# A change to a kernel

A Trainium2 kernel in raw Bass for eight cores. Each change is traced through the code before it is run; then its result is given, and at the end why.

## The inputs

From the reference program:

~~~python
D_MODEL = 1024
BATCH = 1
SEQ = 512
DEPTH = 1
N_META = 16
MLA_HEADS = 8
QK_NOPE_DIM = 128
QK_ROPE_DIM = 64
V_HEAD_DIM = 128
Q_LORA_RANK = 384
KV_LORA_RANK = 256
ROPE_THETA = 10000.0
Q_BLOCK = 128
SOFTMAX_SCALE = (QK_NOPE_DIM + QK_ROPE_DIM) ** -0.5
D_ATTN = MLA_HEADS * V_HEAD_DIM
SSM_HEADS = 16
SSM_HEAD_DIM = 64
SSM_GROUPS = 2
HEADS_PER_GROUP = SSM_HEADS // SSM_GROUPS
SSM_STATE = 128
SSM_CONV = 4
CHUNK = 128
D_SSM = SSM_HEADS * SSM_HEAD_DIM
D_XBC = D_SSM + 2 * SSM_GROUPS * SSM_STATE
D_MIX = D_ATTN + D_SSM
D_FF = 2816
FFN_CONV = 3
EPS = 1e-6
IN_SPLITS = (Q_LORA_RANK, KV_LORA_RANK, QK_ROPE_DIM, D_SSM, D_XBC, SSM_HEADS)
D_IN = sum(IN_SPLITS)
kernel_name = 'hymba_mla_ssd_convffn_layer'
_drawn_inputs = setup_inputs
def setup_inputs(seed: int = 0) -> dict:
    key = jax.random.key(seed)
    ks = jax.random.split(key, 26)
    f32 = jnp.float32
    def nrm(k, shape, scale):
        return scale * jax.random.normal(k, shape, f32)
    def gain(k, n):
        return 1.0 + 0.05 * jax.random.normal(k, (DEPTH, n), f32)
    dt0 = jnp.exp(jax.random.uniform(ks[17], (DEPTH, SSM_HEADS), f32, math.log(1e-3), math.log(1e-1)))
    return {
        'x': nrm(ks[0], (BATCH, SEQ, D_MODEL), 1.0),
        'meta_tokens': nrm(ks[1], (N_META, D_MODEL), 1.0),
        'norm_mix_pre': gain(ks[2], D_MODEL),
        'norm_mix_post': gain(ks[3], D_MODEL),
        'norm_ffn_pre': gain(ks[4], D_MODEL),
        'norm_ffn_post': gain(ks[5], D_MODEL),
        'w_in': nrm(ks[6], (DEPTH, D_MODEL, D_IN), D_MODEL ** -0.5),
        'q_a_norm': gain(ks[7], Q_LORA_RANK),
        'w_uq': nrm(ks[8], (DEPTH, Q_LORA_RANK, MLA_HEADS, QK_NOPE_DIM + QK_ROPE_DIM), Q_LORA_RANK ** -0.5),
        'kv_a_norm': gain(ks[9], KV_LORA_RANK),
        'w_ukv': nrm(ks[10], (DEPTH, KV_LORA_RANK, MLA_HEADS, QK_NOPE_DIM + V_HEAD_DIM), KV_LORA_RANK ** -0.5),
        'attn_out_norm': gain(ks[11], D_ATTN),
        'ssm_conv_w': nrm(ks[12], (DEPTH, SSM_CONV, D_XBC), SSM_CONV ** -0.5),
        'ssm_conv_b': nrm(ks[13], (DEPTH, D_XBC), 0.02),
        'ssm_dt_bias': dt0 + jnp.log(-jnp.expm1(-dt0)),
        'ssm_A_log': jnp.log(jax.random.uniform(ks[14], (DEPTH, SSM_HEADS), f32, 1.0, 16.0)),
        'ssm_D': 1.0 + 0.1 * jax.random.normal(ks[15], (DEPTH, SSM_HEADS), f32),
        'ssm_norm': gain(ks[16], D_SSM),
        'w_out': nrm(ks[18], (DEPTH, D_MIX, D_MODEL), D_MIX ** -0.5),
        'w_up': nrm(ks[19], (DEPTH, D_MODEL, 2 * D_FF), D_MODEL ** -0.5),
        'ffn_conv_w': nrm(ks[20], (DEPTH, FFN_CONV, 2 * D_FF), FFN_CONV ** -0.5),
        'ffn_conv_b': nrm(ks[21], (DEPTH, 2 * D_FF), 0.02),
        'w_down': nrm(ks[22], (DEPTH, D_FF, D_MODEL), D_FF ** -0.5),
    }
def setup_inputs(seed=0):
    import zlib
    import numpy as np
    out = dict(_drawn_inputs(seed))
    spreads = {}
    factors = {'ssm_conv_b': 3.247, 'ffn_conv_b': 3.312}
    for name, (base, spread) in spreads.items():
        noise = np.random.default_rng([zlib.crc32(name.encode()), seed]).standard_normal(out[name].shape)
        drawn = base * np.exp(spread * noise) if base else spread * noise
        out[name] = __import__('jax').numpy.asarray(drawn.astype(out[name].dtype))
    for name, factor in factors.items():
        out[name] = (out[name] * factor).astype(out[name].dtype)
    return out
~~~

## The kernel

This version passes the check below. Parts that the changes do not touch are left out, as marked.

~~~python
from contextlib import ExitStack
import concourse.bass as bass
import numpy as np
from concourse import mybir
F32 = mybir.dt.float32
F32R = mybir.dt.float32r
BF16 = mybir.dt.bfloat16
ALU = mybir.AluOpType
ACT = mybir.ActivationFunctionType
AX = mybir.AxisListType
P = 128
BANK = 512
CORES = 8
D, SEQ, META = 1024, 512, 16
TOK = META + SEQ
OWN = SEQ // CORES
HALO = 2
WIN = OWN + HALO
W0 = TOK - WIN
HALF = TOK // 2
KD = D // P
HEADS, NOPE, ROPE, DV = 8, 128, 64, 128
R_Q, R_KV = 384, 256
KQ, KKV = R_Q // P, R_KV // P
SCALE = float(NOPE + ROPE) ** -0.5
SH, SP, GROUPS, STATE, TAPS = 16, 64, 2, 128, 4
D_SSM = SH * SP
XT = D_SSM // P
HG = SH // GROUPS
GC = HG * SP
CT = XT + 2 * GROUPS
PAST = 4
KEYT = PAST + 1
D_FF, FTAPS = 2816, 3
KF = D_FF // P
CF = 2 * KF
UPC = KF // 2
ROWS = HEADS * WIN
RT = 5
RW = 106
CWIN = 70
EPS = 1e-6
NEG = -1e30
V_PRE = 0
V_QA = V_PRE + KD
V_KVA = V_QA + KQ
V_ATT = V_KVA + KKV
V_SN = V_ATT + HEADS
V_FF = V_SN + XT
V_CW = V_FF + KD
V_CB = V_CW + TAPS * CT
V_FW = V_CB + CT
V_FB = V_FW + FTAPS * CF
V_DTB = V_FB + CF
V_AL = V_DTB + 1
V_VALID = V_AL + 1
NV = V_VALID + PAST
STREAM = (
# ... lines 59 to 67 left out
    + [(f"xs{m}", D, True) for m in range(XT)]
    + [(f"out{k}", D, True) for k in range(2 * KD)]
    + [(f"up{i}", D, True) for i in range(4 * UPC)]
    + [(f"dn{j}", D, True) for j in range(KF)]
)
AT = {name: i for i, (name, _, _) in enumerate(STREAM)}
SPLITS = [name for name, _, split in STREAM if split]
SPLIT_AT = {name: j for j, name in enumerate(SPLITS)}
SLOTS = 9
PARTS = 7
EXTRA = 8
MORE = 5
FFN = AT["up0"]
POOL_ACT = 8
X2_BANKS = (6, 7, 0, 1)
PIECES = ((0, 0, 512), (1, 512, 768), (5, 768, 1024))
POOL_UPPER = ("up5", "up7")
LAST = 4
LEAD = 4
def slot_at(i):
    if i < FFN:
        return i % SLOTS
    if i < FFN + EXTRA:
        return SLOTS + i - FFN
    turn = (i - FFN - EXTRA) % (SLOTS + EXTRA)
    return (FFN + turn) % SLOTS if turn < SLOTS else turn
def part_at(j):
    first = SPLIT_AT["up0"]
    if j < first:
        return j % PARTS
    turn = (j - first) % (PARTS + MORE)
    return PARTS + turn if turn < MORE else (first + turn - MORE) % PARTS
def before(place, i):
    return [b for b in range(i) if place(b) == place(i)]
def on_pool(j):
    name = SPLITS[j]
    if name.startswith("dn"):
        i = j - SPLIT_AT["dn0"]
        return i in (0, 1, 2, 5, 7, 8, 10, 11, 12, 15, 19)
    if name.startswith("up"):
        return int(name[2:]) % 2 == 1
    return name.startswith("xs") or (j > SPLIT_AT["z0"] and (j % 3 == 2 if name[0] in "zo" else j % 2 == 1))
def ffn_plan(c, i):
    return SPLIT_AT["up0"] + 4 * c + PARTS + min(c, 4) + i
def ahead(last, lead):
    last = min(last, len(SPLITS) - 1)
    return max(j for j in range(len(SPLITS)) if j <= last or AT[SPLITS[j]] <= AT[SPLITS[last]] + lead)
def upper_count(j):
    return sum(SPLITS[i] not in POOL_UPPER for i in range(j + 1))
def lower_count(j):
    return sum(on_pool(i) == on_pool(j) for i in range(j + 1))
def layer(nc, x_t, x_win, weights, vectors, skip, gains, cos, sin, rope_win, score_mask, y_t):
    with ExitStack() as ctx:
        def sem(name):
            return ctx.enter_context(nc.semaphore(name))
        top = [(nc.sbuf_base + 63) // 64 * 64]
        def size(shape, dt):
            n = 4 if dt != BF16 else 2
            for s in shape[1:]:
                n *= s
            return n
        def fixed(name, shape, dt=F32):
            t = nc.alloc_sbuf_tensor_at(name, shape, dt, offset=top[0])
            top[0] += (size(shape, dt) + 63) // 64 * 64
            return t
        TB = 4 * TOK
# ... lines 134 to 139 left out
        after = fixed("after", [P, P])
# ... lines 141 to 175 left out
        POOL = 28
        def at(name, shape, off, dt=F32):
            assert off * TB + size(shape, dt) <= POOL * TB, name
            return nc.alloc_sbuf_tensor_at(name, shape, dt, offset=pool0 + int(off * TB))
# ... lines 180 to 226 left out
        ssm_t = at("ssm_t", [P, XT, WIN], 5)
        ssm_hi = at("ssm_hi", [P, XT, WIN], 6, F32R)
        ssm_lo = at("ssm_lo", [P, XT, WIN], 7, F32R)
        gain_b = at("gain_post_and_last", [WIN, 2, D], 8)
        off = [o_x]
        def late(name, shape, dt=F32):
            t = nc.alloc_sbuf_tensor_at(name, shape, dt, offset=off[0])
            off[0] += (size(shape, dt) + 63) // 64 * 64
            assert off[0] <= o_x_end
            return t
        act2 = late("act_parts", [P, KF, 2 * OWN], F32R)
        x2t = late("x2_t", [P, KD, WIN])
        x2hi = late("x2_hi", [P, KD, WIN], F32R)
        x2lo = late("x2_lo", [P, KD, WIN], F32R)
# ... lines 241 to 243 left out
        cv = [late(f"ffn_conv_{i}", [P, 4, OWN]) for i in range(2)]
        mix_n = at("mix_n", [WIN, D], 0)
        junk = at("junk", [WIN, D], 2)
        th = [at(f"ffn_tanh_{i}", [P, 2, OWN], 4 + i / 2) for i in range(2)]
        act_f = [at(f"act_{i}", [P, 2, OWN], 5 + i / 2) for i in range(2)]
        y_sum = at("y_sum", [OWN, D], 6)
        fold = at("fold", [OWN, D], 0)
        y_out = at("y_out", [OWN, D], 4)
        ring0 = top[0]
        assert ring0 + SLOTS * 4 * D <= nc.sbuf_usable_end, (ring0, nc.sbuf_usable_end)
# ... lines 254 to 261 left out
        ps = ctx.enter_context(nc.psum_tensor("ps", [P, 8, BANK], F32))
        s_x = [sem(f"x_landed_{k}") for k in range(KD)]
        s_vec, s_tab, s_xw, s_gain, s_h1_own, s_out = (
            sem(n) for n in ("vectors_landed", "tables_landed", "x_window_landed", "gains_landed", "h1_own_landed",
                             "out_written"))
        s_land = [sem(f"block_landed_{i}") for i in range(SLOTS + EXTRA)]
        s_used = sem("block_multiplied")
# ... lines 269 to 306 left out
        s_ydiag, s_yo, s_yg, s_yn, s_yt, s_ytc, s_shi, s_slo = (
            sem(n) for n in ("y_diag", "y_off_scaled", "y_gated", "y_normed", "y_turned",
                             "ssm_t", "ssm_hi", "ssm_lo"))
        s_mix, s_mixsq, s_mixb, s_down, s_ysq2, s_yb = (
            sem(n) for n in ("mix_half_done", "mix_squared", "mix_bias", "down_piece_done", "y_piece_squared", "y_bias"))
        s_rpost, s_h1, s_rff, s_h1t, s_x2, s_x2hi, s_x2lo = (
            sem(n) for n in ("rstd_post", "h1_ready", "rstd_ffn", "h1_turned", "x2_t", "x2_hi",
                             "x2_lo"))
        s_uc, s_ut, s_fconv, s_fth, s_actf, s_acthi, s_actlo = (
            sem(n) for n in ("u_copied", "u_turned", "ffn_conv", "ffn_tanh", "act_ready", "act_hi", "act_lo"))
        s_vtap = sem("value_tap")
        s_fold, s_ysum, s_rlast, s_y = (
            sem(n) for n in ("fold_copied", "y_summed", "rstd_last", "y_out_ready"))
        def slot_of(name):
            return slot_at(AT[name]), len(before(slot_at, AT[name]))
        def landed(name):
            slot, n = slot_of(name)
            return s_land[slot], 16 * (n + 1)
        def used(name):
            return s_used, AT[name] + 1
        def block_of(name):
            return ring[slot_of(name)[0]][:, 0:STREAM[AT[name]][1]]
        def lower_of(name):
            return wlo[slot_of(name)[0]][:, 0:STREAM[AT[name]][1]]
        def pair(b, r=P, w=HALF):
            return ps[0:r, 2 * b:2 * b + 2, 0:w]
        def two(ap):
            return ap.rearrange("p (a b) -> p a b", a=2)
        def rows(r):
            return min(RW, ROWS - RW * r)
        def key_rows(t):
            return P if t < PAST else TOK - PAST * P
        WHOLE = ((0, HALF), (HALF, TOK))
        TILES = [("kd", 80, WHOLE), ("kv0", P, WHOLE), ("kv1", P, WHOLE), ("B0", P, WHOLE), ("B1", P, WHOLE),
                 ("C0", P, ((TOK - CWIN, TOK),)), ("C1", P, ((TOK - CWIN, TOK),))] + \
                [(f"xs{m}", P, WHOLE) for m in range(XT)]
        TILE = {name: n for n, (name, _, _) in enumerate(TILES)}
        CONVS = ["B0", "B1", "C0", "C1"] + [f"xs{m}" for m in range(XT)]
        CONV_CH = {"B0": XT, "B1": XT + 1, "C0": XT + 2, "C1": XT + 3} | {f"xs{m}": m for m in range(XT)}
        ST_SSQ, ST_RQ, ST_NM, ST_DEN, ST_RDEN, ST_Y, ST_TAIL, ST_LAST, ST_OSQ, ST_EPS = 0, 2, 4, 10, 16, 22, 30, 40, 50, 60
        eps = stat[:, ST_EPS:ST_EPS + 1]
        def col(c, n=P):
            return stat[0:n, c:c + 1]
        block = ctx.enter_context(nc.Block())
        @block.sync
        def _(sp):
            def load(i):
                name, n, _ = STREAM[i]
                slot = slot_at(i)
                if before(slot_at, i):
                    sp.wait_ge(s_used, before(slot_at, i)[-1] + 1)
                sp.dma_start(ring[slot][:, 0:n], weights[name]).then_inc(s_land[slot], 16)
            sp.dma_start(vec[:, :], vectors).then_inc(s_vec, 16)
            sp.dma_start(x32[:, 0, :], x_t[:, 0, :]).then_inc(s_x[0], 16)
            load(0)
            for k in range(1, KD):
                sp.dma_start(x32[:, k, :], x_t[:, k, :]).then_inc(s_x[k], 16)
            load(1)
            sp.dma_start(mask32[:, :], score_mask).then_inc(s_tab, 16)
            sp.dma_start(cos_t[:, :], cos).then_inc(s_tab, 16)
            sp.dma_start(sin_t[:, :], sin).then_inc(s_tab, 16)
            sp.dma_start(rope_q[:, :, :], rope_win).then_inc(s_tab, 16)
            sp.dma_start(skip_b[:, :], skip.broadcast_to([WIN, SH])).then_inc(s_tab, 16)
            for i in range(2, AT["xs0"]):
                load(i)
            sp.dma_start(xw[:, :], x_win).then_inc(s_xw, 16)
            for i in range(AT["xs0"], AT["out2"]):
                load(i)
            sp.wait_ge(s_alo, 1)
            for e in (0, 1, 5, 6):
                load(AT[f"up{e}"])
            for i in range(AT["out2"], AT["out4"]):
                load(i)
            sp.wait_ge(s_M, 1)
            load(AT["up2"])
            for i in range(AT["out4"], AT["out8"]):
                load(i)
            sp.wait_ge(s_alo, 1)
            sp.dma_start(gain_b[:, :, :], gains.unsqueeze(0).broadcast_to([WIN, 2, D])).then_inc(s_gain, 16)
            for i in range(AT["out8"], AT["up0"]):
                load(i)
            sp.wait_ge(s_ydiag, GROUPS)
            load(AT["up4"])
            load(AT["up7"])
            sp.wait_ge(s_yn, GROUPS)
            load(AT["up3"])
            for i in range(AT["up8"], len(STREAM)):
                load(i)
            for p, (_, c0, c1) in enumerate(PIECES):
                sp.wait_ge(s_y, p + 1)
                sp.dma_start(y_t[:, c0:c1], y_out[:, c0:c1]).then_inc(s_out, 16)
            sp.wait_ge(s_out, 16 * len(PIECES))
        @block.gpsimd
        def _(pool):
            n = [0]
            def step(ins):
                ins.then_inc(s_pool, 1)
                n[0] += 1
            def done():
                pool.wait_ge(s_pool, n[0])
            made = [0]
            def lower_upto(last, lead=LEAD):
                while made[0] <= ahead(last, lead):
                    j = made[0]
                    made[0] += 1
                    if on_pool(j):
                        w = STREAM[AT[SPLITS[j]]][1]
                        if SPLITS[j] in POOL_UPPER:
                            pool.wait_ge(*landed(SPLITS[j]))
                            pool.wait_ge(s_used, AT[SPLITS[before(part_at, j)[-1]]] + 1)
                            pool.tensor_copy(whi[part_at(j)][:, 0:w], block_of(SPLITS[j])).then_inc(s_hip, 1)
                            pool.wait_ge(s_hip, POOL_UPPER.index(SPLITS[j]) + 1)
                        else:
                            pool.wait_ge(s_hi, upper_count(j))
                        pool.tensor_tensor(lower_of(SPLITS[j]), block_of(SPLITS[j]),
                                           whi[part_at(j)][:, 0:w].bitcast(F32), ALU.subtract).then_inc(s_lop, 1)
# ... lines 423 to 456 left out
            def over_l(ap):
                return ap.unsqueeze(2).broadcast_to([WIN, SH, WIN])
            def over_h(ap):
                return ap.unsqueeze(1).broadcast_to([WIN, SH, WIN])
# ... lines 461 to 469 left out
            pool.wait_ge(s_kvturn, 1)
            pool.tensor_tensor(kv_lo[:, :, :], kv_t[:, :, :], kv_hi[:, :, :].bitcast(F32), ALU.subtract).then_inc(s_kvlo, 1)
            pool.wait_ge(s_decx, 1)
            pool.tensor_tensor(dec[:, :, :], dec[:, :, :], over_l(smt[0:WIN, PAST, 0:SH]), ALU.mult)\
# ... lines 474 to 481 left out
            pool.wait_ge(s_skipd, 1)
            pool.wait_ge(s_decm, 1)
            pool.tensor_tensor(dec[:, :, :], dec[:, :, :], skip_d[:, :, :], ALU.add).then_inc(s_M, 1)
            for b in range(POOL_ACT):
                lower_upto(ffn_plan(b + 2, 2), 0)
                pool.wait_ge(s_acthi, b + 1)
                pool.tensor_tensor(act2[:, 2 * b:2 * b + 2, OWN:], act_f[b % 2][:, :, :],
                                   act2[:, 2 * b:2 * b + 2, 0:OWN].bitcast(F32), ALU.subtract).then_inc(s_actlo, 1)
            lower_upto(len(SPLITS) - 1)
        @block.scalar
        def _(act):
            sc = nc.scalar
            n = [0]
            def step(ins):
                ins.then_inc(s_act, 1)
                n[0] += 1
            def done():
                act.wait_ge(s_act, n[0])
            made = [0]
            def upper_upto(last, lead=LEAD):
                while made[0] <= ahead(last, lead):
                    j = made[0]
                    made[0] += 1
                    if SPLITS[j] in POOL_UPPER:
                        continue
                    w = STREAM[AT[SPLITS[j]]][1]
                    act.wait_ge(*landed(SPLITS[j]))
                    if before(part_at, j):
                        act.wait_ge(s_used, AT[SPLITS[before(part_at, j)[-1]]] + 1)
                    sc.activation(whi[part_at(j)][:, 0:w], block_of(SPLITS[j]), ACT.Copy).then_inc(s_hi, 1)
            def rstd(dst, src, scale, signal=None, r=P):
                step(sc.activation(dst, src, ACT.Ln, scale=scale, bias=eps[0:r]))
                done()
                ins = sc.activation(dst, dst, ACT.Exp, scale=-0.5)
                if signal is None:
                    step(ins)
                else:
                    ins.then_inc(signal, 1)
            def rstd_of_parts(dst, last, bias, bias_ready, squared, signal):
                act.wait_ge(*bias_ready)
                act.wait_ge(*squared)
                step(sc.activation(dst, last, ACT.Ln, scale=1.0 / D, bias=bias))
                done()
                sc.activation(dst, dst, ACT.Exp, scale=-0.5).then_inc(signal, 1)
# ... lines 526 to 582 left out
            def tanh_of(name, w=TOK):
                i = CONVS.index(name)
                act.wait_ge(s_conv, i + 1)
                if i:
                    act.wait_ge(s_silu, i)
                sc.activation(tanh_c[:, 0:w], conv[i % 2][:, 0:w], ACT.Tanh).then_inc(s_tanh, 1)
# ... lines 589 to 620 left out
            def turned(r):
                act.wait_ge(s_T, r + 1)
                w = rows(r)
                step(sc.activation(probs_t[:, 0:PAST, RW * r:RW * r + w],
                                   ps[:, 4, 0:PAST * w].rearrange("p (t q) -> p t q", q=w), ACT.Copy))
                sc.activation(probs_t[0:TOK - PAST * P, PAST, RW * r:RW * r + w], ps[0:TOK - PAST * P, 5, 0:w],
                              ACT.Copy).then_inc(s_pt, 1)
# ... lines 628 to 663 left out
            def xs_copies(m):
                act.wait_ge(s_xturn, m + 1)
                sc.activation(xs_tok[:, m * P:(m + 1) * P], ps[0:WIN, 5, 0:P], ACT.Copy).then_inc(s_xw_tok, 1)
            def state_copy(d):
                act.wait_ge(s_st, d + 1)
                sc.activation(state[:, 2 * d * P:2 * (d + 1) * P], ps[:, 6, 0:2 * P], ACT.Copy).then_inc(s_stc, 1)
# ... lines 670 to 725 left out
            def u_copy(c):
                act.wait_ge(*used(f"up{4 * c + 3}"))
                act.wait_ge(s_rff, 1)
                if c >= 2:
                    act.wait_ge(s_ut, c - 1)
                sc.activation(u_tm[c % 2][:, :], ps[0:WIN, 4 + c % 2, :], ACT.Copy,
                              scale=col(ST_TAIL + 5, WIN)).then_inc(s_uc, 1)
            def value_tap(b):
                act.wait_ge(s_ut, b + 1)
                if b >= 2:
                    act.wait_ge(s_actf, b - 1)
                w, bias = V_FW + 2 * CF + KF + 2 * b, V_FB + KF + 2 * b
                sc.activation(cv[b % 2][:, 2, :], ps[:, 2 + b % 2, 2:2 + OWN], ACT.Identity, scale=vec[:, w:w + 1],
                              bias=vec[:, bias:bias + 1]).then_inc(s_vtap, 1)
            for c in range(UPC + 2):
                if c < UPC - 1:
                    upper_upto(ffn_plan(c, 2), 0)
                    u_copy(c)
                    upper_upto(ffn_plan(c, 1), 0)
                if c >= 2:
                    b = c - 2
                    if c == UPC:
                        upper_upto(SPLIT_AT["dn10"], 0)
                    act.wait_ge(s_actf, b + 1)
                    sc.activation(act2[:, 2 * b:2 * b + 2, 0:OWN], act_f[b % 2][:, :, :], ACT.Copy).then_inc(s_acthi, 1)
                if 1 <= c <= UPC:
                    b = c - 1
                    value_tap(b)
                    if c == UPC - 2:
                        upper_upto(SPLIT_AT["dn7"], 0)
                        u_copy(UPC - 1)
                    if c < UPC:
                        upper_upto(ffn_plan(c, 5 if c < UPC - 1 else 3), 0)
                    else:
                        upper_upto(SPLIT_AT["dn14"], 0)
                    act.wait_ge(s_fconv, b + 1)
                    if b >= 2:
                        act.wait_ge(s_actf, b - 1)
                    sc.activation(th[b % 2][:, :, :], cv[b % 2][:, 0:2, :], ACT.Tanh).then_inc(s_fth, 1)
            upper_upto(len(SPLITS) - 1)
            sc.preload_act_table_set("natural_log_exp_and_others")
            def fold_piece(p):
                bank, c0, c1 = PIECES[p]
                act.wait_ge(*((s_down, p + 1) if p < 2 else used(f"dn{KF - 1}")))
                sc.activation(fold[:, c0:c1], ps[OWN:2 * OWN, bank, 0:c1 - c0], ACT.Copy).then_inc(s_fold, 1)
            def square_piece(p):
                act.wait_ge(s_ysum, p + 1)
                _, c0, c1 = PIECES[p]
                sc.activation(junk[0:OWN, c0:c1], y_sum[:, c0:c1], ACT.Square, accum_out=col(ST_LAST + p, OWN))\
                    .then_inc(s_ysq2, 1)
            done()
            fold_piece(0)
            fold_piece(1)
            square_piece(0)
            fold_piece(2)
            square_piece(1)
            square_piece(2)
            rstd_of_parts(col(ST_LAST + 4, OWN), col(ST_LAST + 2, OWN), col(ST_LAST + 3, OWN), (s_yb, 2), (s_ysq2, 3),
                          s_rlast)
        @block.vector
        def _(dve):
            ve = nc.vector
            n = [0]
            def step(ins):
                ins.then_inc(s_dve, 1)
                n[0] += 1
            def done():
                dve.wait_ge(s_dve, n[0])
            made = [0]
            def lower_upto(last, lead=LEAD):
                while made[0] <= ahead(last, lead):
                    j = made[0]
                    made[0] += 1
                    if not on_pool(j):
                        w = STREAM[AT[SPLITS[j]]][1]
                        dve.wait_ge(s_hi, upper_count(j))
                        ve.tensor_tensor(lower_of(SPLITS[j]), block_of(SPLITS[j]),
                                         whi[part_at(j)][:, 0:w].bitcast(F32), ALU.subtract).then_inc(s_lov, 1)
            def bias_of(dst, src, squared, signal):
                dve.wait_ge(squared, 1)
                ve.tensor_scalar(dst, src, 1.0 / D, EPS, ALU.mult, ALU.add).then_inc(signal, 1)
            def heads(ap, e=SP):
                return ap.rearrange("p (h e) -> p h e", e=e)
# ... lines 809 to 877 left out
                def tap(t):
                    return vech[:, t * CT + c:t * CT + c + 1]
# ... lines 880 to 888 left out
            def silu(name):
                i = CONVS.index(name)
                w = WIN if name[0] == "C" else TOK
                dst = {"B": b_t, "C": c_t}[name[0]][:, int(name[1]), :] if name[0] in "BC" else conv[i % 2][:, :]
                dve.wait_ge(s_tanh, i + 1)
                ve.scalar_tensor_tensor(dst, tanh_c[:, 0:w], 1.0, conv[i % 2][:, 0:w], ALU.add, ALU.mult)\
                    .then_inc(s_silu, 1)
# ... lines 896 to 911 left out
            def turned_by(table, half=None):
                t = rope_q[:, table, :] if half is None else rope_q[:, table, half]
                return t.unsqueeze(1).broadcast_to([WIN, HEADS, t.shape[-1]])
# ... lines 915 to 942 left out
            def probs_lower(r):
                dve.wait_ge(s_pt, r + 1)
                w, k = rows(r), TOK - PAST * P
                q = slice(RW * r, RW * r + w)
                ve.tensor_tensor(probs_lo[:, :, q], ps[:, 4, 0:PAST * w].rearrange("p (t q) -> p t q", q=w),
                                 probs_t[:, 0:PAST, q].bitcast(F32), ALU.subtract).then_inc(s_plo, 1)
                ve.tensor_tensor(probs_lo_end[:, q], ps[0:k, 5, 0:w], probs_t[0:k, PAST, q].bitcast(F32), ALU.subtract)\
                    .then_inc(s_plo, 1)
# ... lines 951 to 978 left out
            def weigh(m):
                dve.wait_ge(s_xturn, m + 1)
                if m >= 4:
                    dve.wait_ge(s_st, m // 2 - 1)
                w = w_st[:, :, 2 * m:2 * m + 2].unsqueeze(3).broadcast_to([P, PAST, 2, SP])
                ve.tensor_tensor(xdte[m // 2 % 2][:, :, m % 2 * P:(m % 2 + 1) * P].rearrange("p t (h e) -> p t h e", e=SP),
                                 ps[:, 4, :].rearrange("p (t h e) -> p t h e", h=2, e=SP), w, ALU.mult)\
                    .then_inc(s_xdte, 1)
# ... lines 987 to 1031 left out
            lower_upto(SPLIT_AT["up3"], 0)
            dve.wait_ge(s_gain, 16)
            dve.wait_ge(s_xw, 16)
            for half in range(2):
                cols = slice(half * BANK, (half + 1) * BANK)
                dve.wait_ge(s_mixsq, half + 1)
                step(ve.tensor_tensor(mix_n[:, cols], ps[0:WIN, 2 + half, :], gain_b[:, 0, cols], ALU.mult))
                if half == 0:
                    bias_of(col(ST_TAIL + 2, WIN), col(ST_TAIL, WIN), s_mixsq, s_mixb)
            dve.wait_ge(s_rpost, 1)
            done()
            def residual(q):
                cols = slice(q * D // 4, (q + 1) * D // 4)
                ve.scalar_tensor_tensor(h1[:, cols], mix_n[:, cols], col(ST_TAIL + 3, WIN), xw[:, cols], ALU.mult,
                                        ALU.add).then_inc(s_h1, 1)
            def ffn_in(q):
                dve.wait_ge(s_h1t, q + 1)
                ve.tensor_tensor(x2t[:, 2 * q:2 * q + 2, :],
                                 ps[:, X2_BANKS[q], 0:2 * WIN].rearrange("p (t q) -> p t q", q=WIN),
                                 vec[:, V_FF + 2 * q:V_FF + 2 * q + 2].unsqueeze(2).broadcast_to([P, 2, WIN]),
                                 ALU.mult).then_inc(s_x2, 1)
            def ffn_in_lower(q):
                t = slice(2 * q, 2 * q + 2)
                dve.wait_ge(s_x2hi, q + 1)
                ve.tensor_tensor(x2lo[:, t, :], x2t[:, t, :], x2hi[:, t, :].bitcast(F32), ALU.subtract)\
                    .then_inc(s_x2lo, 1)
# ... lines 1058 to 1068 left out
            def ffn_chunk(b):
                dve.wait_ge(s_ut, b + 1)
                if b >= 2:
                    dve.wait_ge(s_actf, b - 1)
                src, dst = (ps[:, 6 + b % 2, :], ps[:, 2 + b % 2, :]), cv[b % 2]
                for t in (2, 1, 0):
                    for i in (0, 1, 3) if t == 2 else range(4):
                        j = 2 * b + i % 2
                        if i < 2:
                            w, bias = vecf[:, t, j:j + 1], vecf[:, FTAPS, j:j + 1]
                        else:
                            w = vec[:, V_FW + t * CF + KF + j:V_FW + t * CF + KF + j + 1]
                            bias = vec[:, V_FB + KF + j:V_FB + KF + j + 1]
                        if t == 2 and i == 3:
                            dve.wait_ge(s_vtap, b + 1)
                        x = src[i // 2][:, i % 2 * WIN + t:i % 2 * WIN + t + OWN]
                        if t == 2:
                            ins = ve.tensor_scalar(dst[:, i, :], x, w, bias, ALU.mult, ALU.add)
                        else:
                            ins = ve.scalar_tensor_tensor(dst[:, i, :], x, w, dst[:, i, :], ALU.mult, ALU.add)
                        if t == 0 and i == 3:
                            ins.then_inc(s_fconv, 1)
                        else:
                            step(ins)
                    if t:
                        done()
            def gate(b):
                dst = cv[b % 2]
                dve.wait_ge(s_fth, b + 1)
                if b >= 2:
                    dve.wait_ge(s_acthi, b - 1)
                    dve.wait_ge(s_actlo, b - 1)
                dve.wait_ge(s_fconv, b + 1)
                step(ve.scalar_tensor_tensor(act_f[b % 2][:, :, :], th[b % 2][:, :, :], 1.0, dst[:, 0:2, :], ALU.add,
                                             ALU.mult))
                done()
                ve.tensor_tensor(act_f[b % 2][:, :, :], act_f[b % 2][:, :, :], dst[:, 2:4, :], ALU.mult)\
                    .then_inc(s_actf, 1)
            def act_lower(b):
                if b == POOL_ACT:
                    dve.wait_ge(s_actlo, POOL_ACT)
                dve.wait_ge(s_acthi, b + 1)
                ve.tensor_tensor(act2[:, 2 * b:2 * b + 2, OWN:], act_f[b % 2][:, :, :],
                                 act2[:, 2 * b:2 * b + 2, 0:OWN].bitcast(F32), ALU.subtract).then_inc(s_actlo, 1)
            for c in range(UPC + 2):
                if c < UPC - 1:
                    lower_upto(ffn_plan(c, 2), 0)
                    if c >= 2 and c - 2 >= POOL_ACT:
                        act_lower(c - 2)
                if c == UPC:
                    lower_upto(SPLIT_AT["dn6"], 0)
                if 1 <= c <= UPC:
                    ffn_chunk(c - 1)
                    if c < UPC - 1:
                        lower_upto(ffn_plan(c, 4), 0)
                    if c >= UPC - 1:
                        act_lower(c - 2)
                        lower_upto(SPLIT_AT["dn5" if c < UPC else "dn10"], 0)
                    gate(c - 1)
                    if c >= UPC - 1:
                        lower_upto(SPLIT_AT["dn10" if c < UPC else "dn17"], 0)
            act_lower(UPC - 1)
            lower_upto(len(SPLITS) - 1)
            def add_parts(p):
                bank, c0, c1 = PIECES[p]
                dve.wait_ge(s_fold, p + 1)
                ve.tensor_tensor(y_sum[:, c0:c1], ps[0:OWN, bank, 0:c1 - c0], fold[:, c0:c1], ALU.add).then_inc(s_ysum, 1)
            def gain_piece(p):
                _, c0, c1 = PIECES[p]
                dve.wait_ge(s_ysum, p + 1)
                step(ve.tensor_tensor(y_out[:, c0:c1], y_sum[:, c0:c1], gain_b[0:OWN, 1, c0:c1], ALU.mult))
            add_parts(0)
            add_parts(1)
            gain_piece(0)
            add_parts(2)
            bias_of(col(ST_LAST + 3, OWN), col(ST_LAST, OWN), s_ysq2, s_yb)
            gain_piece(1)
            dve.wait_ge(s_ysq2, 2)
            dve.wait_ge(s_yb, 1)
            ve.scalar_tensor_tensor(col(ST_LAST + 3, OWN), col(ST_LAST + 1, OWN), 1.0 / D, col(ST_LAST + 3, OWN), ALU.mult,
                                    ALU.add).then_inc(s_yb, 1)
            gain_piece(2)
            dve.wait_ge(s_rlast, 1)
            dve.wait_ge(s_h1_own, 16)
            done()
            for _, c0, c1 in PIECES:
                cols = slice(c0, c1)
                ve.scalar_tensor_tensor(y_out[:, cols], y_out[:, cols], col(ST_LAST + 4, OWN), h1_own[:, cols], ALU.mult,
                                        ALU.add).then_inc(s_y, 1)
        @block.tensor
        def _(pe):
            mm = nc.tensor.matmul
            def split_ready(name):
                j = SPLIT_AT[name]
                pe.wait_ge(s_lop if on_pool(j) else s_lov, lower_count(j))
                return whi[part_at(j)], lower_of(name)
            def turn(out_ap, in_ap, k):
                return nc.tensor.transpose(out_ap, in_ap, ident[0:k, 0:k])
            def tile(name, follow_x=False):
                n = TILE[name]
                _, m, halves = TILES[n]
# ... lines 1170 to 1180 left out
            def rows_by(outs, x_hi, x_lo, hi, lo, cols, first, last):
                for out, w in zip(outs, cols):
                    mm(out, x_hi, hi[:, w], start=first, stop=False)
                    mm(out, x_lo, hi[:, w], start=False, stop=False)
                    ins = mm(out, x_hi, lo[:, w], start=False, stop=last)
                return ins
            HALVES = (slice(0, BANK), slice(BANK, 2 * BANK))
# ... lines 1188 to 1309 left out
            def turn_probs(r):
                w = rows(r)
                for t in range(KEYT):
                    k = key_rows(t)
                    out = ps[:, 4, t * w:(t + 1) * w] if t < PAST else ps[0:k, 5, 0:w]
                    ins = turn(out, probs[r % 2][0:w, t * P:t * P + k], w)
                ins.then_inc(s_T, 1)
            def z_rows(k):
                hi, lo = split_ready(f"z{k}")
                rows_by([ps[0:WIN, 6, :], ps[0:WIN, 7, :]], xhi[:, k, win], xlo[:, k, win], hi, lo, HALVES, k == 0,
                        k == KD - 1).then_inc(s_used, 1)
# ... lines 1321 to 1377 left out
            def past_state(d):
                pe.wait_ge(s_xdte, 2 * d + 2)
                pe.wait_ge(*((s_stc, d) if d else (s_at, 1)))
                g = d // (XT // 2 // GROUPS)
                for t in range(PAST):
                    ins = mm(ps[:, 6, 0:2 * P], b_tok[:, t, g * STATE:(g + 1) * STATE], xdte[d % 2][:, t, :],
                             start=t == 0, stop=t == PAST - 1)
                ins.then_inc(s_st, 1)
            def attn_out(k):
                hi, lo = split_ready(f"out{k}")
                rows_by([ps[0:WIN, 2, :], ps[0:WIN, 3, :]], attn_hi[:, k, :], attn_lo[:, k, :], hi, lo, HALVES, k == 0,
                        False).then_inc(s_used, 1)
# ... lines 1390 to 1402 left out
            def turn_y(g):
                pe.wait_ge(s_yn, g + 1)
                for k in range(4):
                    ins = turn(ps[:, 4 + g, k * WIN:(k + 1) * WIN], y_n[:, (4 * g + k) * P:(4 * g + k + 1) * P], WIN)
                ins.then_inc(s_yt, 1)
# ... lines 1408 to 1464 left out
            def turn_h1(q):
                pe.wait_ge(s_h1, q + 1)
                for k in range(2):
                    c = (2 * q + k) * P
                    ins = turn(ps[:, X2_BANKS[q], k * WIN:(k + 1) * WIN], h1[:, c:c + P], WIN)
                ins.then_inc(s_h1t, 1)
            turn_h1(0)
            turn_h1(1)
            def turn_u(c):
                pe.wait_ge(s_uc, c + 1)
                if c >= 2:
                    pe.wait_ge(s_fconv, c - 1)
                for i in range(4):
                    ins = turn(ps[:, (6, 2)[i // 2] + c % 2, i % 2 * WIN:(i % 2 + 1) * WIN],
                               u_tm[c % 2][:, i * P:(i + 1) * P], WIN)
                ins.then_inc(s_ut, 1)
            for c in range(UPC):
                for i in range(4):
                    if c == 0:
                        pe.wait_ge(s_x2lo, i + 1)
                    if c >= 2 and i == 0:
                        pe.wait_ge(s_uc, c - 1)
                    hi, lo = split_ready(f"up{4 * c + i}")
                    for kk in range(2):
                        k = 2 * i + kk
                        ins = rows_by([ps[0:WIN, 4 + c % 2, :]], x2hi[:, k, :], x2lo[:, k, :], hi, lo, [HALVES[kk]],
                                      k == 0, k == KD - 1)
                    ins.then_inc(s_used, 1)
                    if c == 0 and i < 2:
                        turn_h1(i + 2)
                if c:
                    turn_u(c - 1)
            def down(j, pieces):
                if j % 2 == 0:
                    pe.wait_ge(s_actlo, j // 2 + 1)
                hi, lo = split_ready(f"dn{j}")
                for bank, c0, c1 in pieces:
                    mm(ps[:, bank, 0:c1 - c0], act2[:, j, :], hi[:, c0:c1], start=j == 0, stop=False)
                    ins = mm(ps[:, bank, 0:c1 - c0], act2[:, j, :], lo[:, c0:c1], start=False, stop=j == KF - 1)
                return ins
            for j in range(KF - LAST):
                if j == 2:
                    turn_u(UPC - 1)
                down(j, PIECES).then_inc(s_used, 1)
            for piece in PIECES:
                for j in range(KF - LAST, KF):
                    ins = down(j, (piece,))
                    if piece == PIECES[-1]:
                        ins.then_inc(s_used, 1)
                if piece != PIECES[-1]:
                    ins.then_inc(s_down, 1)
def rope_tables(dim, theta=10000.0):
    f = np.float32
    inv = (f(theta) ** (-np.arange(0, dim, 2, dtype=f) / f(dim))).astype(f)
    ang = inv[:, None] * np.arange(TOK, dtype=f)[None, :]
    c, s = np.cos(ang).astype(f), np.sin(ang).astype(f)
    return np.concatenate([c, c]), np.concatenate([-s, s])
def columns(v):
    return np.ascontiguousarray(v).reshape(-1, P).T
def k_tiles(w):
    return w.reshape(w.shape[0] // P, P, w.shape[1]).transpose(1, 0, 2)
# ... lines 1526 to 1560 left out
def kernel(x, meta_tokens, norm_mix_pre, norm_mix_post, norm_ffn_pre, norm_ffn_post, w_in, q_a_norm, w_uq, kv_a_norm,
# ... lines 1562 to 1574 left out
    gains = np.concatenate([np.asarray(norm_mix_post), np.asarray(norm_ffn_post)])
# ... lines 1576 to 1578 left out
    for core in range(CORES):
# ... lines 1580 to 1600 left out
    dram = {name: nc.dram_tensor(name, a.shape, F32, kind="ExternalInput").ap() for name, a in maps[0].items()}
    y = nc.dram_tensor("y_own_d", (OWN, D), F32, kind="ExternalOutput").ap()
# ... lines 1603 to 1607 left out
~~~

## The check

Each version is built for the chip and then run in the instruction-level simulator with its race detector on. The run must end, and the outputs must be finite and agree with the reference within bounds. A version can fail by a data race, a semaphore race, a deadlock, NaN or inf, wrong values, a read of memory that it has not written, or a refusal by the build. The simulator fills memory that was never written with NaN and refuses most reads of bytes that still belong to an earlier tile.

## Change 1, to the kernel above

~~~diff
--- before.py
+++ after.py
@@ -68,7 +68,7 @@
     + [(f"xs{m}", D, True) for m in range(XT)]
     + [(f"out{k}", D, True) for k in range(2 * KD)]
     + [(f"up{i}", D, True) for i in range(4 * UPC)]
-    + [(f"dn{j}", D, True) for j in range(KF)]
+    + [(f"dn{j}", D, False) for j in range(KF)]
 )
 AT = {name: i for i, (name, _, _) in enumerate(STREAM)}
 SPLITS = [name for name, _, split in STREAM if split]
@@ -78,11 +78,8 @@
 EXTRA = 8
 MORE = 5
 FFN = AT["up0"]
-POOL_ACT = 8
 X2_BANKS = (6, 7, 0, 1)
-PIECES = ((0, 0, 512), (1, 512, 768), (5, 768, 1024))
 POOL_UPPER = ("up5", "up7")
-LAST = 4
 LEAD = 4
 def slot_at(i):
     if i < FFN:
@@ -101,9 +98,6 @@
     return [b for b in range(i) if place(b) == place(i)]
 def on_pool(j):
     name = SPLITS[j]
-    if name.startswith("dn"):
-        i = j - SPLIT_AT["dn0"]
-        return i in (0, 1, 2, 5, 7, 8, 10, 11, 12, 15, 19)
     if name.startswith("up"):
         return int(name[2:]) % 2 == 1
     return name.startswith("xs") or (j > SPLIT_AT["z0"] and (j % 3 == 2 if name[0] in "zo" else j % 2 == 1))
@@ -227,14 +221,14 @@
         ssm_t = at("ssm_t", [P, XT, WIN], 5)
         ssm_hi = at("ssm_hi", [P, XT, WIN], 6, F32R)
         ssm_lo = at("ssm_lo", [P, XT, WIN], 7, F32R)
-        gain_b = at("gain_post_and_last", [WIN, 2, D], 8)
+        gain_b = at("gain_post_and_last", [P, 2, D], 8)
         off = [o_x]
         def late(name, shape, dt=F32):
             t = nc.alloc_sbuf_tensor_at(name, shape, dt, offset=off[0])
             off[0] += (size(shape, dt) + 63) // 64 * 64
             assert off[0] <= o_x_end
             return t
-        act2 = late("act_parts", [P, KF, 2 * OWN], F32R)
+        act = late("act", [P, KF, OWN])
         x2t = late("x2_t", [P, KD, WIN])
         x2hi = late("x2_hi", [P, KD, WIN], F32R)
         x2lo = late("x2_lo", [P, KD, WIN], F32R)
@@ -245,9 +239,6 @@
         mix_n = at("mix_n", [WIN, D], 0)
         junk = at("junk", [WIN, D], 2)
         th = [at(f"ffn_tanh_{i}", [P, 2, OWN], 4 + i / 2) for i in range(2)]
-        act_f = [at(f"act_{i}", [P, 2, OWN], 5 + i / 2) for i in range(2)]
-        y_sum = at("y_sum", [OWN, D], 6)
-        fold = at("fold", [OWN, D], 0)
         y_out = at("y_out", [OWN, D], 4)
         ring0 = top[0]
         assert ring0 + SLOTS * 4 * D <= nc.sbuf_usable_end, (ring0, nc.sbuf_usable_end)
@@ -307,16 +298,15 @@
         s_ydiag, s_yo, s_yg, s_yn, s_yt, s_ytc, s_shi, s_slo = (
             sem(n) for n in ("y_diag", "y_off_scaled", "y_gated", "y_normed", "y_turned",
                              "ssm_t", "ssm_hi", "ssm_lo"))
-        s_mix, s_mixsq, s_mixb, s_down, s_ysq2, s_yb = (
-            sem(n) for n in ("mix_half_done", "mix_squared", "mix_bias", "down_piece_done", "y_piece_squared", "y_bias"))
+        s_mix, s_mixsq, s_mixb, s_ysq2, s_yb = (
+            sem(n) for n in ("mix_half_done", "mix_squared", "mix_bias", "y_half_squared", "y_bias"))
         s_rpost, s_h1, s_rff, s_h1t, s_x2, s_x2hi, s_x2lo = (
             sem(n) for n in ("rstd_post", "h1_ready", "rstd_ffn", "h1_turned", "x2_t", "x2_hi",
                              "x2_lo"))
-        s_uc, s_ut, s_fconv, s_fth, s_actf, s_acthi, s_actlo = (
-            sem(n) for n in ("u_copied", "u_turned", "ffn_conv", "ffn_tanh", "act_ready", "act_hi", "act_lo"))
+        s_uc, s_ut, s_fconv, s_fth, s_actf = (
+            sem(n) for n in ("u_copied", "u_turned", "ffn_conv", "ffn_tanh", "act_ready"))
         s_vtap = sem("value_tap")
-        s_fold, s_ysum, s_rlast, s_y = (
-            sem(n) for n in ("fold_copied", "y_summed", "rstd_last", "y_out_ready"))
+        s_rlast, s_y, s_ygain = sem("rstd_last"), sem("y_out_ready"), sem("y_half_by_gain")
         def slot_of(name):
             return slot_at(AT[name]), len(before(slot_at, AT[name]))
         def landed(name):
@@ -382,7 +372,7 @@
             for i in range(AT["out4"], AT["out8"]):
                 load(i)
             sp.wait_ge(s_alo, 1)
-            sp.dma_start(gain_b[:, :, :], gains.unsqueeze(0).broadcast_to([WIN, 2, D])).then_inc(s_gain, 16)
+            sp.dma_start(gain_b[:, :, :], gains.unsqueeze(0).broadcast_to([P, 2, D])).then_inc(s_gain, 16)
             for i in range(AT["out8"], AT["up0"]):
                 load(i)
             sp.wait_ge(s_ydiag, GROUPS)
@@ -392,10 +382,11 @@
             load(AT["up3"])
             for i in range(AT["up8"], len(STREAM)):
                 load(i)
-            for p, (_, c0, c1) in enumerate(PIECES):
-                sp.wait_ge(s_y, p + 1)
-                sp.dma_start(y_t[:, c0:c1], y_out[:, c0:c1]).then_inc(s_out, 16)
-            sp.wait_ge(s_out, 16 * len(PIECES))
+            for half in range(2):
+                cols = slice(half * BANK, (half + 1) * BANK)
+                sp.wait_ge(s_y, half + 1)
+                sp.dma_start(y_t[:, cols], y_out[:, cols]).then_inc(s_out, 16)
+            sp.wait_ge(s_out, 16 * 2)
         @block.gpsimd
         def _(pool):
             n = [0]
@@ -482,11 +473,6 @@
             pool.wait_ge(s_skipd, 1)
             pool.wait_ge(s_decm, 1)
             pool.tensor_tensor(dec[:, :, :], dec[:, :, :], skip_d[:, :, :], ALU.add).then_inc(s_M, 1)
-            for b in range(POOL_ACT):
-                lower_upto(ffn_plan(b + 2, 2), 0)
-                pool.wait_ge(s_acthi, b + 1)
-                pool.tensor_tensor(act2[:, 2 * b:2 * b + 2, OWN:], act_f[b % 2][:, :, :],
-                                   act2[:, 2 * b:2 * b + 2, 0:OWN].bitcast(F32), ALU.subtract).then_inc(s_actlo, 1)
             lower_upto(len(SPLITS) - 1)
         @block.scalar
         def _(act):
@@ -742,45 +728,28 @@
                     upper_upto(ffn_plan(c, 2), 0)
                     u_copy(c)
                     upper_upto(ffn_plan(c, 1), 0)
-                if c >= 2:
-                    b = c - 2
-                    if c == UPC:
-                        upper_upto(SPLIT_AT["dn10"], 0)
-                    act.wait_ge(s_actf, b + 1)
-                    sc.activation(act2[:, 2 * b:2 * b + 2, 0:OWN], act_f[b % 2][:, :, :], ACT.Copy).then_inc(s_acthi, 1)
                 if 1 <= c <= UPC:
                     b = c - 1
                     value_tap(b)
                     if c == UPC - 2:
-                        upper_upto(SPLIT_AT["dn7"], 0)
+                        upper_upto(len(SPLITS) - 1)
                         u_copy(UPC - 1)
                     if c < UPC:
                         upper_upto(ffn_plan(c, 5 if c < UPC - 1 else 3), 0)
-                    else:
-                        upper_upto(SPLIT_AT["dn14"], 0)
                     act.wait_ge(s_fconv, b + 1)
                     if b >= 2:
                         act.wait_ge(s_actf, b - 1)
                     sc.activation(th[b % 2][:, :, :], cv[b % 2][:, 0:2, :], ACT.Tanh).then_inc(s_fth, 1)
             upper_upto(len(SPLITS) - 1)
             sc.preload_act_table_set("natural_log_exp_and_others")
-            def fold_piece(p):
-                bank, c0, c1 = PIECES[p]
-                act.wait_ge(*((s_down, p + 1) if p < 2 else used(f"dn{KF - 1}")))
-                sc.activation(fold[:, c0:c1], ps[OWN:2 * OWN, bank, 0:c1 - c0], ACT.Copy).then_inc(s_fold, 1)
-            def square_piece(p):
-                act.wait_ge(s_ysum, p + 1)
-                _, c0, c1 = PIECES[p]
-                sc.activation(junk[0:OWN, c0:c1], y_sum[:, c0:c1], ACT.Square, accum_out=col(ST_LAST + p, OWN))\
-                    .then_inc(s_ysq2, 1)
-            done()
-            fold_piece(0)
-            fold_piece(1)
-            square_piece(0)
-            fold_piece(2)
-            square_piece(1)
-            square_piece(2)
-            rstd_of_parts(col(ST_LAST + 4, OWN), col(ST_LAST + 2, OWN), col(ST_LAST + 3, OWN), (s_yb, 2), (s_ysq2, 3),
+            done()
+            act.wait_ge(*used(f"dn{KF - 1}"))
+            for half in range(2):
+                if half:
+                    act.wait_ge(s_ygain, 1)
+                sc.activation(junk[0:OWN, half * BANK:(half + 1) * BANK], ps[half * OWN:(half + 1) * OWN, half, :],
+                              ACT.Square, accum_out=col(ST_LAST + half, OWN)).then_inc(s_ysq2, 1)
+            rstd_of_parts(col(ST_LAST + 4, OWN), col(ST_LAST + 1, OWN), col(ST_LAST + 3, OWN), (s_yb, 1), (s_ysq2, 2),
                           s_rlast)
         @block.vector
         def _(dve):
@@ -1035,7 +1004,7 @@
             for half in range(2):
                 cols = slice(half * BANK, (half + 1) * BANK)
                 dve.wait_ge(s_mixsq, half + 1)
-                step(ve.tensor_tensor(mix_n[:, cols], ps[0:WIN, 2 + half, :], gain_b[:, 0, cols], ALU.mult))
+                step(ve.tensor_tensor(mix_n[:, cols], ps[0:WIN, 2 + half, :], gain_b[0:WIN, 0, cols], ALU.mult))
                 if half == 0:
                     bias_of(col(ST_TAIL + 2, WIN), col(ST_TAIL, WIN), s_mixsq, s_mixb)
             dve.wait_ge(s_rpost, 1)
@@ -1093,66 +1062,30 @@
                     if t:
                         done()
             def gate(b):
-                dst = cv[b % 2]
+                dst, out = cv[b % 2], act[:, 2 * b:2 * b + 2, :]
                 dve.wait_ge(s_fth, b + 1)
-                if b >= 2:
-                    dve.wait_ge(s_acthi, b - 1)
-                    dve.wait_ge(s_actlo, b - 1)
                 dve.wait_ge(s_fconv, b + 1)
-                step(ve.scalar_tensor_tensor(act_f[b % 2][:, :, :], th[b % 2][:, :, :], 1.0, dst[:, 0:2, :], ALU.add,
-                                             ALU.mult))
+                step(ve.scalar_tensor_tensor(out, th[b % 2][:, :, :], 1.0, dst[:, 0:2, :], ALU.add, ALU.mult))
                 done()
-                ve.tensor_tensor(act_f[b % 2][:, :, :], act_f[b % 2][:, :, :], dst[:, 2:4, :], ALU.mult)\
-                    .then_inc(s_actf, 1)
-            def act_lower(b):
-                if b == POOL_ACT:
-                    dve.wait_ge(s_actlo, POOL_ACT)
-                dve.wait_ge(s_acthi, b + 1)
-                ve.tensor_tensor(act2[:, 2 * b:2 * b + 2, OWN:], act_f[b % 2][:, :, :],
-                                 act2[:, 2 * b:2 * b + 2, 0:OWN].bitcast(F32), ALU.subtract).then_inc(s_actlo, 1)
-            for c in range(UPC + 2):
+                ve.tensor_tensor(out, out, dst[:, 2:4, :], ALU.mult).then_inc(s_actf, 1)
+            for c in range(UPC + 1):
                 if c < UPC - 1:
                     lower_upto(ffn_plan(c, 2), 0)
-                    if c >= 2 and c - 2 >= POOL_ACT:
-                        act_lower(c - 2)
-                if c == UPC:
-                    lower_upto(SPLIT_AT["dn6"], 0)
-                if 1 <= c <= UPC:
+                if c:
                     ffn_chunk(c - 1)
-                    if c < UPC - 1:
-                        lower_upto(ffn_plan(c, 4), 0)
-                    if c >= UPC - 1:
-                        act_lower(c - 2)
-                        lower_upto(SPLIT_AT["dn5" if c < UPC else "dn10"], 0)
+                    lower_upto(ffn_plan(c, 4), 0)
                     gate(c - 1)
-                    if c >= UPC - 1:
-                        lower_upto(SPLIT_AT["dn10" if c < UPC else "dn17"], 0)
-            act_lower(UPC - 1)
-            lower_upto(len(SPLITS) - 1)
-            def add_parts(p):
-                bank, c0, c1 = PIECES[p]
-                dve.wait_ge(s_fold, p + 1)
-                ve.tensor_tensor(y_sum[:, c0:c1], ps[0:OWN, bank, 0:c1 - c0], fold[:, c0:c1], ALU.add).then_inc(s_ysum, 1)
-            def gain_piece(p):
-                _, c0, c1 = PIECES[p]
-                dve.wait_ge(s_ysum, p + 1)
-                step(ve.tensor_tensor(y_out[:, c0:c1], y_sum[:, c0:c1], gain_b[0:OWN, 1, c0:c1], ALU.mult))
-            add_parts(0)
-            add_parts(1)
-            gain_piece(0)
-            add_parts(2)
-            bias_of(col(ST_LAST + 3, OWN), col(ST_LAST, OWN), s_ysq2, s_yb)
-            gain_piece(1)
-            dve.wait_ge(s_ysq2, 2)
-            dve.wait_ge(s_yb, 1)
-            ve.scalar_tensor_tensor(col(ST_LAST + 3, OWN), col(ST_LAST + 1, OWN), 1.0 / D, col(ST_LAST + 3, OWN), ALU.mult,
-                                    ALU.add).then_inc(s_yb, 1)
-            gain_piece(2)
+            dve.wait_ge(*used(f"dn{KF - 1}"))
+            for half in (1, 0):
+                cols, r = slice(half * BANK, (half + 1) * BANK), slice(half * OWN, (half + 1) * OWN)
+                if half == 0:
+                    bias_of(col(ST_LAST + 3, OWN), col(ST_LAST, OWN), s_ysq2, s_yb)
+                ve.tensor_tensor(y_out[:, cols], ps[r, half, :], gain_b[r, 1, cols], ALU.mult).then_inc(s_ygain, 1)
             dve.wait_ge(s_rlast, 1)
             dve.wait_ge(s_h1_own, 16)
-            done()
-            for _, c0, c1 in PIECES:
-                cols = slice(c0, c1)
+            dve.wait_ge(s_ygain, 2)
+            for half in range(2):
+                cols = slice(half * BANK, (half + 1) * BANK)
                 ve.scalar_tensor_tensor(y_out[:, cols], y_out[:, cols], col(ST_LAST + 4, OWN), h1_own[:, cols], ALU.mult,
                                         ALU.add).then_inc(s_y, 1)
         @block.tensor
@@ -1494,25 +1427,18 @@
                         turn_h1(i + 2)
                 if c:
                     turn_u(c - 1)
-            def down(j, pieces):
-                if j % 2 == 0:
-                    pe.wait_ge(s_actlo, j // 2 + 1)
-                hi, lo = split_ready(f"dn{j}")
-                for bank, c0, c1 in pieces:
-                    mm(ps[:, bank, 0:c1 - c0], act2[:, j, :], hi[:, c0:c1], start=j == 0, stop=False)
-                    ins = mm(ps[:, bank, 0:c1 - c0], act2[:, j, :], lo[:, c0:c1], start=False, stop=j == KF - 1)
-                return ins
-            for j in range(KF - LAST):
+            def down(j):
+                pe.wait_ge(s_actf, j // 2 + 1)
+                pe.wait_ge(*landed(f"dn{j}"))
+                w = block_of(f"dn{j}")
+                for half in range(2):
+                    ins = mm(ps[half * OWN:(half + 1) * OWN, half, :], act[:, j, :], w[:, HALVES[half]], start=j == 0,
+                             stop=j == KF - 1)
+                ins.then_inc(s_used, 1)
+            for j in range(KF):
                 if j == 2:
                     turn_u(UPC - 1)
-                down(j, PIECES).then_inc(s_used, 1)
-            for piece in PIECES:
-                for j in range(KF - LAST, KF):
-                    ins = down(j, (piece,))
-                    if piece == PIECES[-1]:
-                        ins.then_inc(s_used, 1)
-                if piece != PIECES[-1]:
-                    ins.then_inc(s_down, 1)
+                down(j)
 def rope_tables(dim, theta=10000.0):
     f = np.float32
     inv = (f(theta) ** (-np.arange(0, dim, 2, dtype=f) / f(dim))).astype(f)
~~~

### Trace

1. Hunks in order.
   - STREAM: the `dn` entries get split flag False.
   - POOL_ACT, PIECES, LAST and the `dn` arm of `on_pool` go.
   - `gain_b` grows from 66 to 128 partitions.
   - `act2` [P,22,128] F32R becomes `act` [P,22,64] F32.
   - `act_f`, `y_sum` and `fold` go.
   - Semaphores `s_down`, `s_acthi`, `s_actlo`, `s_fold`, `s_ysum` go; `s_ygain` comes.
   - sync: the gain load has 128 rows; two output DMAs, `s_out` to 32.
   - gpsimd: the activation-lower loop goes.
   - scalar: high-part copies and `dn` splits go; the tail squares two halves from banks 0 and 1.
   - vector: `gate` writes `act`; `act_lower` goes; the tail has two gain products.
   - tensor: `down` does plain F32 matmuls to `ps[0:64,0,:]` and `ps[64:128,1,:]`.

2. Stream indices. `AT` ignores the flag, so `slot_at`, `used` and `landed` are unchanged. SPLITS now ends at up43. With S = SPLIT_AT["up0"], `part_at` for every `up` is unchanged. Every plan beyond S+43 is clipped by `last = min(last, len(SPLITS) - 1)`. No printed line still asks for `SPLIT_AT["dn..."]`.

3. Name `act`: does the new buffer collide with the engine parameter? Inside `@block.scalar` the parameter `act` shadows the tensor, and that block no longer touches the tensor. `gate` and `down` are in blocks whose parameters are `dve` and `pe`, so they see the tensor.

4. Space. `act` takes 22·64·4 = 5632 bytes against 11264, so the later `late` tensors move down 5632 bytes inside the same region. Could x2t now meet live x data? x2t is written after `s_h1t`, hence after the mixing output and every `z_rows` and `attn_out` matmul. The first owners of that region are in lines left out; nothing printed shows a late reader.

5. `gain_b` still has 8192 bytes per partition at offset 8 (16896 to 25088 bytes of the pool). New are rows 66 to 127. Any 128-row tensor there already had rows 0 to 65 overwritten after the same `s_alo` wait. Only an access confined to upper rows would be newly exposed, and none is printed. Row slice `gain_b[0:WIN, 0, cols]` matches `mix_n`.

6. Split schedule, c=0: ACT and DVE plans are those of the old code. Middle, c=7: ACT runs `upper_upto(ffn_plan(7, 5))`, S+44 clipped to S+43. up43 reuses the part of up31 (12 back), so it waits for up31 used. PE at chunk 7 waits `s_uc` ≥ 6 and before it `turn_u(5)` with `s_fconv` ≥ 4, both reached. The lower parts of up28 and up30 come from the DVE plan at c=5 (S+33). No cycle.

7. Last trips. ACT c=9: `u_copy(9)`, `value_tap(8)`, all splits, then `u_copy(10)`, needing up43 used. PE chunk 10 needs `s_uc` ≥ 9 and parts already made, so it runs. `value_tap(8)` needs `s_ut` ≥ 9 from `turn_u(8)`, which needs `s_fconv` ≥ 7 from chunk 6, done in DVE c=7. DVE now runs c=0..11, so c=11 gives `ffn_chunk(10)` and `gate(10)`: eleven increments of `s_actf`. ACT c=12 does nothing.

8. Removed waits in `gate`: `s_acthi` and `s_actlo` guarded reuse of `act_f`. Now each b has its own columns 2b and 2b+1 of `act`, so no reuse exists. The in-place second product follows `step(...)` and `done()`, which supplies the semaphore needed for a same-engine read after write. Reuse of `th` and `cv` stays under `s_actf` ≥ b−1.

9. gpsimd without its loop runs `lower_upto` to the end. Could it overwrite a `wlo` slot early? An ordinary block waits `s_hi`, which follows ACT's `landed`, which follows the load's `s_used` wait for the old occupant. up5 and up7 wait `landed` and the part's `s_used` themselves.

10. `down`. `landed(f"dn{j}")` is met by that block's own DMA at 16·(n+1); a later load into the slot needs this block's `s_used`. down(0) waits `s_actf` ≥ 1; down(20) waits 11. down(0) and down(1) precede `turn_u(10)`, which waits `s_uc` 11 and `s_fconv` 9; DVE chunk 10 waits that turn. down(2) needs `s_actf` 2. No cycle. `s_used` rises once per `dn`, ending at len(STREAM).

11. PSUM for `down`. Banks 0 and 1 last held `turn_h1(2)` and `turn_h1(3)`, read before `s_x2lo` reached 4. The outputs are 64×512 fp32, one bank each. Output partition 64 is an allowed column-tile start, and `act[:, j, :]` has K=128, M=64. Per the Trainium skill's PSUM page, `first_mm` clears only the written quadrants of its own bank: bank 0 quadrants 0 and 1, bank 1 quadrants 2 and 3. The groups are independent. Both operands are F32, so no mixed types arise.

12. Tail conflicts. ACT squares bank 0 first; DVE multiplies half 1, bank 1. ACT takes bank 1 only after `act.wait_ge(s_ygain, 1)`; DVE takes bank 0 only after `bias_of` has waited `s_ysq2` ≥ 1. The banks swap through completion semaphores, each first increment coming from an instruction that needs nothing from the other engine. Neither collision nor deadlock follows. Each semaphore has one strict-FIFO producer.

13. Tail operands. Half 1 reads `ps[64:128, 1, :]` and `gain_b[64:128, 1, ...]`, one PSUM and one SBUF input on the same partitions, writing rows 0 to 63. The rule about two SBUF inputs in different quadrants is not touched. ACT likewise reads rows 64 to 127 into rows 0 to 63, as `fold_piece` did. Reads cover only rows written by the matmuls.

14. Values. `bias_of` gives sum0/D + EPS in column +3; Ln with scale 1/D on column +1 gives log of the full mean plus EPS, then Exp(−0.5·). It waits `s_yb` 1 and `s_ysq2` 2. The Ln/Exp pair has its `done()`. The final product waits `s_rlast`, `s_h1_own` and `s_ygain` 2, so the removed `done()` is covered.

15. Aliases. `y_out` spans offsets 4 to 5.94, over `th` (4, 4.5). Its write waits for dn21 used, after every `s_actf`; the `th` reads were closed by `done()` in `gate`. `junk` is 2 to 3.94, disjoint. Output DMAs wait `s_y` 1 and 2 for their own halves.

16. Weighing. No fault was found. The riskiest new access is the shared reading of banks 0 and 1 by two engines, closed by `act.wait_ge(s_ygain, 1)` and the `s_ysq2` wait in `bias_of`. Remaining doubt lies in the F32 output at partition 64 and in region owners not printed. The forecast is a pass.

Verdict before the run: it passes the check (chance of passing: 86 in 100).

### Result

The version passed the check. It also gave the right result on a Trainium2 chip.

## Why change 1 passed

A near version failed with a data race:

~~~text
PsumBankConflict: PSUM bank conflict (core 0): Activation READ(ps) and the earlier DVE READ(ps) both use PSUM bank 0, partitions 0-31, and nothing orders them: the earlier instruction is DVE instruction #372 and engine Activation is only synchronized with DVE instructions through #371.
Prior Instruction I-1944 : DVE TensorTensor wait:S[block_multiplied]>=118 out=[dt.float32@y_out_165_set:[[1024, 64], [1, 512]]] in=[dt.float32@ps_set:[[4096, 64], [1, 512]], dt.float32@gain_post_and_last_150_set+1024:[[2048, 64], [1, 512]]] op=AluOpType.mult  update:S[vector_steps]++1
[cut]
~~~

From that version to this one:

~~~diff
--- before.py
+++ after.py
@@ -307,5 +307,5 @@
             sem(n) for n in ("u_copied", "u_turned", "ffn_conv", "ffn_tanh", "act_ready"))
         s_vtap = sem("value_tap")
-        s_rlast, s_y = sem("rstd_last"), sem("y_out_ready")
+        s_rlast, s_y, s_ygain = sem("rstd_last"), sem("y_out_ready"), sem("y_half_by_gain")
         def slot_of(name):
             return slot_at(AT[name]), len(before(slot_at, AT[name]))
@@ -746,4 +746,6 @@
             act.wait_ge(*used(f"dn{KF - 1}"))
             for half in range(2):
+                if half:
+                    act.wait_ge(s_ygain, 1)
                 sc.activation(junk[0:OWN, half * BANK:(half + 1) * BANK], ps[half * OWN:(half + 1) * OWN, half, :],
                               ACT.Square, accum_out=col(ST_LAST + half, OWN)).then_inc(s_ysq2, 1)
@@ -1075,12 +1077,12 @@
                     gate(c - 1)
             dve.wait_ge(*used(f"dn{KF - 1}"))
-            for half in range(2):
+            for half in (1, 0):
                 cols, r = slice(half * BANK, (half + 1) * BANK), slice(half * OWN, (half + 1) * OWN)
-                step(ve.tensor_tensor(y_out[:, cols], ps[r, half, :], gain_b[r, 1, cols], ALU.mult))
                 if half == 0:
                     bias_of(col(ST_LAST + 3, OWN), col(ST_LAST, OWN), s_ysq2, s_yb)
+                ve.tensor_tensor(y_out[:, cols], ps[r, half, :], gain_b[r, 1, cols], ALU.mult).then_inc(s_ygain, 1)
             dve.wait_ge(s_rlast, 1)
             dve.wait_ge(s_h1_own, 16)
-            done()
+            dve.wait_ge(s_ygain, 2)
             for half in range(2):
                 cols = slice(half * BANK, (half + 1) * BANK)
~~~

The most fragile place is the tail, where the squares on ScalarE and the gain products on VectorE both read PSUM banks 0 and 1. The PSUM skill page gives the deciding rule: two engines must not access one bank × quadrant at once, and two reads count. Both engines start from the same wait, `used(f"dn{KF - 1}")`, which orders neither against the other.

The passing version crosses the banks. ScalarE squares bank 0 while VectorE multiplies bank 1, because the loop is `for half in (1, 0)`. ScalarE enters bank 1 only after `act.wait_ge(s_ygain, 1)`. VectorE enters bank 0 only after `bias_of` has waited for `s_ysq2` ≥ 1. Neither first access needs the other engine, so the exchange cannot lock.

The near version ran `range(2)`, with the half-0 product before `bias_of` and no wait in ScalarE's loop. Its message names I-1944, a multiply into `y_out` that waits only for `block_multiplied` ≥ 118, against an Activation read of bank 0. That read is the half-0 square, the only ScalarE instruction after the shared wait that reads bank 0. Bank 1 was equally open there, since both second halves could run once the first square had completed; no message shows it.

`down` also holds: the halves use separate banks and quadrants, so neither `first_mm` clears the other's bits.

The trace in hindsight. Step 12 decided it, naming both waits and why they cannot deadlock. One detail in step 6 is false: "The lower parts of up28 and up30 come from the DVE plan at c=5 (S+33)". `ffn_plan(4, 2)` is S+29, which covers up28, and `ffn_plan(4, 4)` is S+31, which covers up30, so both are made at c=4. The conclusion of no cycle stands. Steps 4 and 5 rested partly on left-out owners of the x region and of the pool rows 66 to 127. The pass settles for the checker the doubts about those owners and about F32 output at partition 64; the right result on the chip supports the latter there too.

To carry over. When a tail is rewritten so that ScalarE and VectorE both read matmul results directly from PSUM, check for every bank × quadrant that a completion semaphore orders the two reads. A shared wait on the matmul does not do this.
